# A change to a kernel

A Trainium2 kernel in raw Bass. Each change is traced through the code before it is run; then its result is given, and at the end why.

## The inputs

From the reference program:

~~~python
D_MODEL = 1024
BATCH = 1
SEQ = 512
DEPTH = 2
DEC_BATCH = 8
DEC_SEQ = 8
PAST_LEN = 2048
PAGE_SIZE = 128
HEAD_DIM = 64
N_HEADS = D_MODEL // HEAD_DIM
H_A = N_HEADS // 2
KVH_A = 2
G_A = H_A // KVH_A
H_B = N_HEADS - H_A
CMP_LEN = 32
CMP_STRIDE = 16
CMP_HIDDEN = 2 * HEAD_DIM
SEL_LEN = 64
SEL_TOP = 16
WIN_A = 512
DIL_CONFIGS = ((128, 1), (512, 4), (2048, 16))
WIN_B = 2048
D_FF = 4 * D_MODEL
BLOCK = 128
RMS_EPS = 1e-6
NEG = -1e30
FORCE = 1e9
SCALE = HEAD_DIM ** -0.5
SPLITS = (H_A * HEAD_DIM, 2 * KVH_A * HEAD_DIM, 2 * KVH_A * HEAD_DIM, 2 * KVH_A * HEAD_DIM,
          3 * H_A, H_B * HEAD_DIM, 2 * H_B * HEAD_DIM)
D_IN = sum(SPLITS)
kernel_name = 'nsa_dilated_hybrid_decode'
_drawn_inputs = setup_inputs
def setup_inputs(seed: int = 0) -> dict:
    key = jax.random.key(seed)
    ks = jax.random.split(key, 20)
    n_pages = PAST_LEN // PAGE_SIZE
    n_used = DEC_BATCH * n_pages
    n_pool = -(-(n_used * 5) // 4)
    nrm = jax.random.normal
    f32 = jnp.float32
    page_table = jax.random.permutation(ks[0], n_pool)[:n_used].reshape(DEC_BATCH, n_pages).astype(jnp.int32)
    return {
        'x_prompt': nrm(ks[1], (BATCH, SEQ, D_MODEL), f32),
        'x_sample': nrm(ks[2], (DEC_BATCH, DEC_SEQ, D_MODEL), f32),
        'cache_kv_cmp': nrm(ks[3], (DEPTH, n_pool, PAGE_SIZE, 2, KVH_A, HEAD_DIM), f32),
        'cache_kv_sel': nrm(ks[4], (DEPTH, n_pool, PAGE_SIZE, 2, KVH_A, HEAD_DIM), f32),
        'state_kv_win': nrm(ks[5], (DEPTH, DEC_BATCH, min(WIN_A, PAST_LEN), 2, KVH_A, HEAD_DIM), f32),
        'state_kv_dil': nrm(ks[6], (DEPTH, DEC_BATCH, min(WIN_B, PAST_LEN), 2, H_B, HEAD_DIM), f32),
        'page_table': page_table,
        'norm_attn': 1.0 + 0.02 * nrm(ks[7], (DEPTH, D_MODEL), f32),
        'w_in': nrm(ks[8], (DEPTH, D_MODEL, D_IN), f32) * D_MODEL ** -0.5,
        'cmp_pe': 0.1 * nrm(ks[9], (DEPTH, 2, CMP_LEN, HEAD_DIM), f32),
        'cmp_w1': nrm(ks[10], (DEPTH, 2, CMP_LEN, HEAD_DIM, CMP_HIDDEN), f32) * (CMP_LEN * HEAD_DIM) ** -0.5,
        'cmp_w2': nrm(ks[11], (DEPTH, 2, CMP_HIDDEN, HEAD_DIM), f32) * CMP_HIDDEN ** -0.5,
        'w_out': nrm(ks[12], (DEPTH, D_MODEL, D_MODEL), f32) * D_MODEL ** -0.5,
        'norm_mlp': 1.0 + 0.02 * nrm(ks[13], (DEPTH, D_MODEL), f32),
        'w_up': nrm(ks[14], (DEPTH, D_MODEL, D_FF), f32) * D_MODEL ** -0.5,
        'w_down': nrm(ks[15], (DEPTH, D_FF, D_MODEL), f32) * D_FF ** -0.5,
        'norm_final': 1.0 + 0.02 * nrm(ks[16], (D_MODEL,), f32),
    }
def setup_inputs(seed=0):
    import zlib
    import numpy as np
    out = dict(_drawn_inputs(seed))
    spreads = {}
    factors = {}
    for name, (base, spread) in spreads.items():
        noise = np.random.default_rng([zlib.crc32(name.encode()), seed]).standard_normal(out[name].shape)
        drawn = base * np.exp(spread * noise) if base else spread * noise
        out[name] = __import__('jax').numpy.asarray(drawn.astype(out[name].dtype))
    for name, factor in factors.items():
        out[name] = (out[name] * factor).astype(out[name].dtype)
    return out
~~~

## The kernel

This version passes the check below. Parts that the changes do not touch are left out, as marked.

~~~python
from contextlib import ExitStack
import concourse.bass as bass
import numpy as np
from concourse import mybir
F32 = mybir.dt.float32
I32 = mybir.dt.int32
ALU = mybir.AluOpType
ACT = mybir.ActivationFunctionType
X = mybir.AxisListType.X
ds = bass.ds
P = 128
D = 1024
# ... lines 13 to 15 left out
NB, NS = 8, 8
# ... lines 17 to 22 left out
NT = 5
# ... lines 24 to 26 left out
CH = 512
# ... lines 28 to 37 left out
NZ = len(Z_CHUNKS) * NT
NZT = 5 * NT
FIRST = ("ident", "mhalf", "all_ones")
STG = 4
# ... lines 42 to 46 left out
NU = len(UNITS)
# ... lines 48 to 52 left out
STEPS_L = ROUNDS * STEPS
TD_SD, TD_PTC, TD_PTW, TD_PTD, TD_PTS, TD_N = 0, 1, 2, 3, 4, 6
# ... lines 55 to 59 left out
EX_CMP, EX_WIN, EX_DIL, EX_SEL = 1, 2, 3, 4
ND_TILES, ND_A = 13, 5
# ... lines 62 to 133 left out
        self.sem, self.per, self.unit = ctx.enter_context(nc.semaphore(name)), per, unit
    def at(self, i, k):
        return i * (self.per * self.unit) + (k * self.unit + 1)
def build(nc, i, o):
    ctx = ExitStack()
    with ctx:
# ... lines 140 to 143 left out
        def ev(name, per):
            return Count(ctx, nc, name, per)
        const = {n: sb("c_" + n, *a.shape) for n, a in constants().items() if n in FIRST}
        packed, at = sb("constants", *shape_constants()["constants"].shape), 0
# ... lines 148 to 171 left out
        stat = sb("stat", P, 64)
# ... lines 173 to 203 left out
        kda, kdb = part(6656, ND_A, CH), part(9216, 4, CH)
# ... lines 205 to 221 left out
        ptw = part(stg_at + 1024, 5, 64)
        ptd = part(stg_at + 1344, 4, P)
# ... lines 224 to 237 left out
        bank = [ctx.enter_context(nc.psum_tensor(f"bank{n}", [P, 512], F32)) for n in range(8)]
        first_ld, c_ld = load_sem("first_constants_loaded", 0), load_sem("constants_loaded", 0)
# ... lines 240 to 244 left out
        x_tr, x_put, x_h = ev("rows_transposed", 2 * NT), ev("rows_kept", 2 * NT), ev("rows_gained", 2 * NT)
        sq, sq_pair, sq_add = ev("squares", 8), ev("squares_paired", 2), ev("squares_added", 3)
        n_sum, n_eps, n_pow = ev("norm_sums", 1), ev("norm_means", 1), ev("norm_powers", 1)
        n_rec, n_diag, n_scale = ev("norm_inverses", 1), ev("norm_diagonals", 1), ev("norm_scales", 2)
        h_rdy, w_gain = ev("gained", 16), ev("weights_gained", 16)
        z_mm = ev("z_products", NZ)
        z_stg = ev("z_staged", NZ)
# ... lines 252 to 254 left out
        g_exp = ev("gates_exp", NT)
# ... lines 256 to 261 left out
        z_out = [load_sem(f"z_stored{s}", slot_n[s]) for s in range(STG)]
# ... lines 263 to 268 left out
        hid_p, hexp_p, hdone_p = ev("prompt_hidden", 2), ev("prompt_hidden_exp", 2), ev("prompt_hidden_done", 2)
        kvc_p, kvc_pk = ev("prompt_compressed", 2), ev("prompt_compressed_kept", 2)
        a_s, a_sb, a_e = ev("scores", STEPS_L), ev("scores_biased", STEPS_L), ev("probs", STEPS_L)
        a_t, a_pt, a_o = ev("probs_transposed", STEPS_L), ev("probsT_kept", STEPS_L), ev("outputs", STEPS_L)
        a_acc = ev("outputs_added", STEPS_L)
        a_bias = ev("head_bias", 8)
        a_q = ev("pair_queries", 8)
        s_q, s_clear = ev("batch_queries", 1), ev("query_strips_cleared", 1)
        og_t, og_k = ev("pair_transposed", 8), ev("pair_kept", 8)
# ... lines 278 to 284 stand in the diff
        s_max = ev("sample_max", 2)
        s_bm = ev("selection_bias", 1)
        s_mask = ev("selection_mask", 1)
        s_gs = ev("group_sums_scaled", 1)
# ... lines 289 to 295 stand in the diff
        ch_h = ev("vector_order_hidden", 4)
        ch_l, ch_a, ch_s = ev("vector_order_layer", CH_L), ev("vector_order_prompt", CH_A), ev("vector_order_batch", CH_S)
        s_comb = ev("weights_combined", 4 * NU)
        ma_full, mb_full, mc_full = ev("bank_a_full", 2 * NU), ev("bank_b_full", 3 * NU), ev("bank_c_full", 2 * NU)
        m1_kept, m_taken = ev("m1_kept", NU), ev("unit_banks_taken", 6 * NU)
        x_add, acc_add, r_mul = ev("residual_added", 12 + 32), ev("blocks_added", 24), ev("blocks_scaled", 32)
        th_rdy, td_rdy = ev("h_combined", 20), ev("u_combined", 16)
        u_relu, u_sq = ev("u_relu", 16), ev("u_squared", 16)
        tail = ev("last_weights_used", 1)
        y_tr, y_kept = ev("final_transposed", 2 * NT), [ev(f"final_kept{n}", NT) for n in range(2)]
        fin_out = [load_sem(f"final_stored{n}", 1) for n in range(2)]
        win_out = load_sem("window_state_stored", 0)
        waits_taken_sp, waits_taken_act, waits_taken_pool, waits_taken_pe, waits_taken_dve = (
            ctx.enter_context(nc.semaphore(f"waits_taken_{e}")) for e in ("sp", "act", "pool", "pe", "dve"))
# ... lines 310 to 316 stand in the diff
            "vector": [cleared, x_h, sq_pair, sq_add, n_eps, n_rec, n_diag, z_te, g_rdy, sg_rdy, pb_rdy, xt_p, hdone_p, kvc_pk, a_sb, a_acc, a_bias, og_k,
                       td_used, sc_used, s_max, s_mask, s_gs, h_done, s_least, d_scaled, o_scaled, out_put, ch_l, ch_a, ch_s, ch_h, m_taken, x_add, acc_add, r_mul, th_rdy, td_rdy,
                       y_kept[0]],
        }
        def begin(eng, name):
# ... lines 322 to 331 left out
        def _(sp):
# ... lines 333 to 340 left out
            with sp.Fori(0, DEPTH) as l:
                L = ds(l, 1)
# ... lines 343 to 360 left out
                def load_prompt_chunks():
                    for t in range(4):
                        n = NT + t
                        sp.wait_ge(z_out[n % STG].sem, z_out[n % STG].at(l, store_at[n]))
# ... lines 365 to 386 left out
                def page_numbers(b):
                    return [sp.value_load(pages[0:1, ds(b * NPG + g, 1)], min_val=0, max_val=POOL - 1) for g in range(NPG)]
                def page_rows(page, g, cache, dst, sem):
                    sp.dma_start(dst[:, g, :], i[cache][L, ds(page, 1)].rearrange("o q p f -> (o q p) f")).then_inc(
                        sem.sem, 16)
                def of_batch(name, b):
                    return i[name][L, ds(b, 1)].rearrange("o q p g f -> (o q p) g f")
# ... lines 394 to 396 left out
                def load_selected(page):
                    for g in range(NPG):
                        page_rows(page[g], g, "cache_kv_sel", kvsel, sel_ld)
                def load_window(b):
                    sp.dma_start(kw_sb, of_batch("window_tiles", b)).then_inc(win_ld.sem, 16)
# ... lines 402 to 410 stand in the diff
                sp.wait_ge(z_mm.sem, z_mm.at(l, NT * 5))
                sp.sem_inc(waits_taken_sp, 1)
                page = page_numbers(0)
                load_raw(page, range(NPG))
                sp.wait_ge(z_mm.sem, z_mm.at(l, NT * 6))
                sp.sem_inc(waits_taken_sp, 1)
                load_selected(page)
                for s in range(STG):
                    sp.wait_ge(z_out[s].sem, z_out[s].at(l, slot_n[s]))
                    sp.sem_inc(waits_taken_sp, 1)
                sp.wait_ge(z_v.sem, z_v.at(l, 3 * NT))
                sp.wait_ge(z_tr.sem, z_tr.at(l, NZT))
                load_window(0)
                sp.wait_ge(og_k.sem, og_k.at(l, 8))
                load_dilated_k(0)
# ... lines 426 to 432 stand in the diff
                    load_raw(page, range(0, 9))
                    sp.wait_ge(td_full.sem, td_full.at(it, TD_SD + 1))
                    load_dilated_k(b + 1)
                    load_raw(page, range(9, NPG))
                    sp.wait_ge(win_pv.sem, win_pv.at(it, 1))
                    sp.wait_ge(od_full.sem, od_full.at(it, 1))
                    load_window(b + 1)
                    load_dilated_v(b + 1)
# ... lines 441 to 447 stand in the diff
                        sp.sem_inc(waits_taken_sp, 1)
                    elif n < WS:
                        sp.wait_ge(oa_full.sem, oa_full.at(l * NB + NB - 1, 1))
                    else:
# ... lines 452 to 459 left out
        def _(act):
            begin(act, "scalar")
            copy = nc.scalar.copy
            def values_before(n):
                return sum(z_kind(q)[0] in ("cs", "wg", "vb") for q in range(n))
            def squares(r, q, odd):
                for e in range(2):
                    if q >= 2:
                        act.wait_ge(sq_add.sem, sq_add.at(r, q - 1))
                    nc.scalar.activation(xsq[odd][:, q % 2, e, :], xT[:, q + 4 * e, :], ACT.Square,
                                         scale=D ** -0.5).then_inc(sq.sem, 1)
            def gain_of(n, k):
                return gains[:, ds(n, 1), k:k + 1].rearrange("p o k -> p (o k)")
            def gained(l, j):
                for n, (k, half) in enumerate(((j, 0), (4 + j, 1), (4 + j, 0), (j, 1))):
# ... lines 475 to 477 left out
                    nc.scalar.activation(hT[:, k, cols], xT[:, k, cols], ACT.Copy,
                                         scale=gain_of(l * 2 + 2, k)).then_inc(h_rdy.sem, 1)
            def gain_weights(l, u):
# ... lines 481 to 489 left out
                last.then_inc(w_gain.sem, 1)
            def keep_m1(l, u):
# ... lines 492 to 494 left out
                copy(m1_sb[:, u % 2, :], bank[3 * (u % 2)][:, 0:HALF]).then_inc(m1_kept.sem, 1)
            def out_rows(n, l):
                kind, t = z_kind(n)
                R, L = ROWS[t], ds(l, 1)
                s = stg[:, n % STG, :]
                def put(name, cols, lo=0, hi=None):
# ... lines 501 to 507 left out
                    act.dma_start(dst, s[0:R, cols[0]:cols[1]]).then_inc(z_out[n % STG].sem, 16)
# ... lines 509 to 517 left out
            def project(l):
                for n in range(NZ):
# ... lines 520 to 523 left out
                    if n >= STG:
                        act.wait_ge(z_tr.sem, z_tr.at(l, min(n - STG + 1, NZT)))
                        act.wait_ge(z_v.sem, z_v.at(l, values_before(n - STG + 1)))
                        act.wait_ge(z_out[n % STG].sem, z_out[n % STG].at(l, store_at[n - STG]))
# ... lines 528 to 531 left out
                    if kind == "qa":
                        nc.scalar.activation(
                            s.rearrange("p (g k d) -> p k g d", g=4, k=2),
                            z.rearrange("p (k g d) -> p k g d", g=4, k=2), ACT.Copy, scale=r).then_inc(
                                z_stg.sem, 1)
                    else:
                        nc.scalar.activation(s, z, ACT.Copy, scale=r).then_inc(z_stg.sem, 1)
                    if kind in ("qa", "qb"):
                        continue
                    act.wait_ge(z_stg.sem, z_stg.at(l, n + 1))
                    out_rows(n, l)
                    if kind == "wg":
                        nc.scalar.activation(gate[0:R, t, :], s[:, 256:280], ACT.Exp, scale=-1.0).then_inc(
                            g_exp.sem, 1)
            def prompt_steps(l, g, first, last, ends):
                for m in range(first, last):
                    n = g * STEPS + m
                    if m < STEPS or not ends:
                        w = step_keys(m % STEPS)
                        act.wait_ge(a_sb.sem, a_sb.at(l, n + 1))
                        nc.scalar.activation(
                            p_sb[:, m % 4, 0:w], p_sb[:, m % 4, 0:w], ACT.Exp, scale=-1.0,
                            bias=stat[:, 16 + m % 4:17 + m % 4], accum_out=stat[:, 32 + m % 8:33 + m % 8]).then_inc(
                            a_e.sem, 1)
                    if m >= 2 and (m - 2 < STEPS or not ends):
# ... lines 557 to 561 left out
                        copy(p_pt[0:R, m % 2, 0:cols], bank[2 + m % 2][0:R, 0:cols]).then_inc(a_pt.sem, 1)
            for t in range(NT):
                R = ROWS[t]
                for half in range(2):
                    act.wait_ge(x_tr.sem, x_tr.at(0, 2 * t + half + 1))
                    copy(xT[:, half * 4:half * 4 + 4, t * P:t * P + R],
                         bank[2 * (t % 2) + half][:].rearrange("p (j c) -> p j c", j=4)[:, :, 0:R]).then_inc(x_put.sem, 1)
            act.wait_ge(x_put.sem, x_put.at(0, 2 * NT))
            for q in range(4):
                squares(0, q, 0)
            act.sem_inc(h_rdy.sem, 16)
            act.dma_start(packed[:], i["constants"]).then_inc(c_ld.sem, 16)
            act.dma_start(pages[0:1, :], i["page_table"].rearrange("(o b) g -> o (b g)", o=1)).then_inc(c_ld.sem, 16)
            with act.Fori(0, DEPTH) as l:
                project(l)
                for s in range(2):
# ... lines 578 to 580 left out
                    nc.scalar.activation(he[:, 0:2 * NCK_P], bank[2 + s][:, 0:2 * NCK_P], ACT.Exp,
                                         scale=-1.0, bias=ncbias[:, s:s + 1]).then_inc(hexp_p.sem, 1)
# ... lines 583 to 586 left out
                def hidden_exp(it):
                    for s in range(2):
                        act.wait_ge(h_full.sem, h_full.at(it, s + 1))
                        act.wait_ge(h_done.sem, h_done.at(it, s))
                        nc.scalar.activation(
# ... lines 592 to 607 stand in the diff
                    act.wait_ge(td_full.sem, td_full.at(it, TD_PTS + 2))
# ... lines 609 to 617 stand in the diff
                        keep_m1(l, u + 1)
                    if kind == "up":
                        act.wait_ge(m_taken.sem, m_taken.at(l, 6 * u + 6))
                        v = uT[c % 2].rearrange("p (e q) t -> p q e t", e=2)[:, j]
                        n = 4 * c + j
                        nc.scalar.activation(v, v, ACT.Relu).then_inc(u_relu.sem, 1)
                        act.wait_ge(u_relu.sem, u_relu.at(l, n + 1))
                        nc.scalar.activation(v, v, ACT.Square).then_inc(u_sq.sem, 1)
# ... lines 626 to 636 left out
            for t in range(NT):
                R = ROWS[t]
                act.wait_ge(y_tr.sem, y_tr.at(0, 2 * t + 2))
                nc.scalar.activation(x_rows[0:R, t, CH:D], bank[2 * (t % 2) + 1][0:R, :], ACT.Copy,
                                     scale=stat[0:R, 8 + t:9 + t]).then_inc(y_kept[1].sem, 1)
                act.wait_ge(y_kept[1].sem, y_kept[1].at(0, t + 1))
                act.wait_ge(y_kept[0].sem, y_kept[0].at(0, t + 1))
                dst = o["y_p"][0, t * P:(t + 1) * P, :] if t < 4 else o["y_s"].rearrange("b t d -> (b t) d")
                act.dma_start(dst, x_rows[0:R, t, :]).then_inc(fin_out[t % 2].sem, 16)
            act.wait_ge(fin_out[0].sem, fin_out[0].at(0, 3))
            act.wait_ge(fin_out[1].sem, fin_out[1].at(0, 2))
            for s in range(STG):
                act.wait_ge(z_out[s].sem, z_out[s].at(DEPTH - 1, slot_n[s]))
        @block.gpsimd
        def _(pool):
# ... lines 652 to 657 left out
            def combine_weights(l, u):
# ... lines 659 to 661 left out
                if kind == "up":
                    pool.wait_ge(w_gain.sem, w_gain.at(l, 4 * c + j + 1))
# ... lines 664 to 675 left out
            with pool.Fori(0, DEPTH) as l:
                powers(l, l * 2)
                for n in range(NZ):
# ... lines 679 to 684 left out
                    pool.wait_ge(z_stg.sem, z_stg.at(l, n + 1))
                    pool.sem_inc(waits_taken_pool, 1)
                    nc.gpsimd.tensor_copy(dst, stg[0:R, n % STG, src:src + w]).then_inc(z_v.sem, 1)
                pool.wait_ge(c_ld.sem, c_ld.at(0, 2))
# ... lines 689 to 695 left out
                def dilated_pair(g):
                    nc.gpsimd.tensor_copy(p_k, kbT[:, ds(g, 1), :].rearrange("p o c -> p (o c)"))
                    queries(p_qd, qbT[:, ds(g, 1), :]).then_inc(a_q.sem, 1)
# ... lines 699 to 703 left out
                with pool.Fori(0, ROUNDS - 1) as g:
                    pool.wait_ge(a_s.sem, a_s.at(l, g * STEPS + STEPS_A))
                    queries(p_q, qaT[:, ds(g + 1, 1), :]).then_inc(a_q.sem, 1)
# ... lines 707 to 710 left out
                def batch_queries(b):
                    for a, block in ((0, 0), (0, 1), (0, 3), (1, 1), (1, 3), (2, 0)):
# ... lines 713 to 715 left out
                        nc.gpsimd.tensor_copy(to, qdb[:, :, ds(b, 1), 4 * half:4 * half + 4, :].rearrange(
                            "p q o t k -> p q (o t) k"))
                    nc.gpsimd.tensor_copy(q_s[:], qd[:, ds(b, 1), :].rearrange("p o r -> p (o r)")).then_inc(
# ... lines 719 to 735 left out
                with pool.Fori(0, NB - 1) as b:
# ... lines 737 to 739 left out
                    pool.wait_ge(td_full.sem, td_full.at(it, TD_SD + 1))
                    pool.sem_inc(waits_taken_pool, 1)
                    batch_queries(b + 1)
                    pool.wait_ge(s_exp.sem, s_exp.at(it, EX_SEL))
# ... lines 744 to 755 left out
        def _(pe):
            begin(pe, "tensor")
            mm, tr = nc.tensor.matmul, nc.tensor.transpose
            def rows_transposes():
                for t in range(NT):
                    R = ROWS[t]
                    pe.wait_ge(x_ld[t].sem, x_ld[t].at(0, 1))
                    for half in range(2):
                        if t >= 2:
                            pe.wait_ge(x_put.sem, x_put.at(0, 2 * (t - 2) + half + 1))
                            pe.sem_inc(waits_taken_pe, 1)
# ... lines 767 to 771 left out
            def norm_sums(r, odd, B):
                ones, S = const["all_ones"][:], B[:, 400:400 + NT]
                pe.wait_ge(sq_add.sem, sq_add.at(r, 3))
                pe.sem_inc(waits_taken_pe, 1)
                for e in range(3):
                    if e:
                        pe.wait_ge(sq.sem, sq.at(r, 6 + e))
                        pe.sem_inc(waits_taken_pe, 1)
# ... lines 780 to 784 left out
            def norm_scales(l):
                ones = const["all_ones"][:]
                pe.wait_ge(n_diag.sem, n_diag.at(l, 1))
                pe.sem_inc(waits_taken_pe, 1)
# ... lines 789 to 826 left out
            def unit(l, u):
# ... lines 828 to 832 left out
                if kind == "down" and j == 0:
                    pe.wait_ge(u_sq.sem, u_sq.at(l, 4 * c + 4))
                if kind == "up":
                    pe.wait_ge(w_gain.sem, w_gain.at(l, 4 * c + j + 1))
                    pe.sem_inc(waits_taken_pe, 1)
# ... lines 838 to 842 left out
                if u in (0, U_UP):
                    if u == U_UP:
                        pe.wait_ge(x_add.sem, x_add.at(l, 11))
                    pe.wait_ge(m1_kept.sem, m1_kept.at(l, u + 1))
# ... lines 847 to 852 left out
                pe.sem_inc(waits_taken_pe, 1)
# ... lines 854 to 859 left out
                if u not in (0, U_UP):
                    pe.wait_ge(m1_kept.sem, m1_kept.at(l, u + 1))
# ... lines 862 to 872 left out
            def z_transposes(l, n):
# ... lines 874 to 878 left out
                pe.wait_ge(z_stg.sem, z_stg.at(l, n + 1))
                if n >= 2:
                    pe.wait_ge(z_te.sem, z_te.at(l, n - 1))
                    pe.sem_inc(waits_taken_pe, 1)
# ... lines 883 to 886 left out
            def project(l):
                pe.wait_ge(h_rdy.sem, h_rdy.at(l, 15))
                for n in range(NZ + 1):
                    if n == 1:
                        norm_sums(l * 2, 0, bank[3])
                        pe.wait_ge(h_rdy.sem, h_rdy.at(l, 16))
                    if n < NZ:
# ... lines 894 to 897 left out
                        if n >= 2:
                            pe.wait_ge(z_stg.sem, z_stg.at(l, n - 1))
# ... lines 900 to 905 left out
            def chunk_transposes(l, s):
                n = NCK_P
                for j in range(4):
                    u = 4 * s + j
                    pe.wait_ge(xt_p.sem, xt_p.at(l, max(u - 1, 0)))
                    pe.sem_inc(waits_taken_pe, 1)
# ... lines 912 to 926 left out
            def step_scores(l, g, m):
# ... lines 928 to 932 left out
                if m == 0:
                    pe.wait_ge(a_q.sem, a_q.at(l, 2 * g + 1))
                    pe.sem_inc(waits_taken_pe, 1)
                if m == STEPS_A:
                    pe.wait_ge(a_q.sem, a_q.at(l, 2 * g + 2))
                    pe.sem_inc(waits_taken_pe, 1)
# ... lines 939 to 942 left out
            def step_transposes(l, g, m):
                n, w = g * STEPS + m, step_keys(m)
                pe.wait_ge(a_e.sem, a_e.at(l, n + 1))
                if not isinstance(n, int) or n >= 2:
                    pe.wait_ge(a_pt.sem, a_pt.at(l, n - 1))
# ... lines 948 to 953 left out
            def step_outputs(l, g, m):
                n, w = g * STEPS + m, step_keys(m)
                pe.wait_ge(a_pt.sem, a_pt.at(l, n + 1))
# ... lines 957 to 960 left out
                else:
                    for c in range(w // P):
                        v = (vst[:, c, (br - 1) * P:br * P] if m < STEPS_A else
                             vst[:, c, ds(256 + g * P, P)])
# ... lines 965 to 989 left out
            with pe.Fori(0, DEPTH) as l:
                project(l)
                pe.wait_ge(c_ld.sem, c_ld.at(0, 2))
# ... lines 993 to 1010 left out
                pe.sem_inc(waits_taken_pe, 1)
# ... lines 1012 to 1016 left out
                pe.sem_inc(waits_taken_pe, 1)
# ... lines 1018 to 1030 left out
                def batch(it, more):
                    pe.wait_ge(td_used.sem, td_used.at(it, 0))
                    pe.wait_ge(s_q.sem, s_q.at(it, 1))
                    pe.wait_ge(kda_ld.sem, kda_ld.at(it, 1))
                    S = bank[TD_SD % 2]
                    def dilated_scores(j, p):
                        tile = kdb[:, j - ND_A, :] if ND_A <= j < ND_A + 4 else kda[:, j % (ND_A + 4), :]
                        e, g = (0, 0) if j == 0 else (1, j - 1) if j < ND_A else (2, (j - ND_A) % 4)
                        late = j >= ND_A + 4
# ... lines 1040 to 1051 left out
                    dilated_class(1).then_inc(kda_used.sem, 1)
                    pe.wait_ge(kdb_ld.sem, kdb_ld.at(it, 1))
                    dilated_class(ND_A)
# ... lines 1055 to 1079 left out
                    pe.wait_ge(kda_ld.sem, kda_ld.at(it, 2))
                    dilated_class(ND_A + 4).then_inc(td_full.sem, 1)
                    B = bank[SC_BANK[SC_IMP]]
                    pe.wait_ge(s_gs.sem, s_gs.at(it, 1))
                    pe.sem_inc(waits_taken_pe, 1)
                    mm(B[:, 0:P], gs[:], s_c, start=True, stop=True).then_inc(sc_full.sem, 1)
                    pe.wait_ge(td_used.sem, td_used.at(it, max(TD_PTC - 1, 0)))
                    pe.sem_inc(waits_taken_pe, 1)
                    tr(bank[TD_PTC % 2][:, 0:64], s_c, ident[0:64, 0:64]).then_inc(td_full.sem, 1)
                    pe.wait_ge(sel_ld.sem, sel_ld.at(it, NPG))
                    for u in range(2):
                        pe.wait_ge(sc_used.sem, sc_used.at(it, (SC_NEW, SC_IMP)[u] + 1))
                        for h, rows in enumerate((low, high)):
                            last = mm(bank[SC_BANK[SC_SEL + u]][rows, :], q_a,
                                      kvsel[:, 8 * h + 4 * u:8 * h + 4 * u + 4, 0:128], start=True, stop=True,
# ... lines 1095 to 1101 stand in the diff
                        R = P if c < 4 else 64
# ... lines 1103 to 1116 stand in the diff
                            mm(bank[SC_BANK[SC_LEAST]][:, 0:1], const["other_half"][:], sm[:, 19:20], start=True,
                               stop=True).then_inc(sc_full.sem, 1)
                        e, g = (0, 0) if j == 0 else (1, j - 1) if j < ND_A else (2, (j - ND_A) % 4)
                        late = j >= ND_A + 4
                        M = P if e == 0 else 8 if e == 2 and not late else 16
                        at = 32 * g + (16 if late else 0)
                        mm(bank[7][32 * g:32 * g + M, :], ptd[:, e, at:at + M], vd[:, j, :], start=(j == 0), stop=False,
                           skip_group_check=True)
                    mm(bank[7][:], ptd[0:64, 3, :], vsm[:, 256:768], start=False, stop=True,
                       skip_group_check=True).then_inc(od_full.sem, 1)
                    pe.wait_ge(sc_used.sem, sc_used.at(it, 0))
                    O = bank[6][:, 0:P]
                    mm(O[low], ptc, vc, start=True, stop=True, skip_group_check=True)
                    for c in range(4):
                        mm(O[high], ptw[:, c, :], kw_sb[:, c, 128:256], start=(c == 0), stop=False, skip_group_check=True)
                    mm(O[high], ptw[0:64, 4, :], vsm[:, 128:256], start=False, stop=True,
# ... lines 1133 to 1140 stand in the diff
                        last.then_inc(td_full.sem, 1)
                    B = bank[SC_BANK[SC_SUM]]
                    tr(B[low, 64:P], s_sel[low, PAST // 2:PAST // 2 + 64], ident[low, 0:64])
                    mm(B[:, 0:1], const["both_halves"][:], stat[:, 31:32], start=True, stop=True,
                       skip_group_check=True).then_inc(sc_full.sem, 1)
                    if more:
                        pe.wait_ge(raw_ld.sem, raw_ld.at(it + 1, NPG))
                        compress(0, 0, 3)
# ... lines 1149 to 1155 stand in the diff
                            mm(O[rows], pts[:, c, rows], kvsel[:, 8 * h + c, 128:256], start=(c == 0),
                               stop=(c == 7 and h == 1), skip_group_check=True)
                    pe.wait_ge(sc_used.sem, sc_used.at(it, SC_SUM + 1))
                    pe.sem_inc(waits_taken_pe, 1)
                    mm(O[low], ptsn, vsm[:, 0:128], start=False, stop=True, skip_group_check=True).then_inc(oa_full.sem, 1)
# ... lines 1161 to 1180 left out
                with pe.Fori(0, NB - 1) as b:
                    batch(l * NB + b, True)
                batch(l * NB + NB - 1, False)
# ... lines 1184 to 1190 left out
            for t in range(NT):
                R = ROWS[t]
                pe.wait_ge(h_rdy.sem, h_rdy.at(DEPTH, 15 if t < 2 else 16))
                if t == 2:
                    norm_sums(2 * DEPTH, 0, bank[6])
                for half in range(2):
                    if t >= 2:
                        pe.wait_ge(y_kept[half].sem, y_kept[half].at(0, t - 1))
                        pe.sem_inc(waits_taken_pe, 1)
# ... lines 1200 to 1204 left out
        def _(dve):
# ... lines 1206 to 1213 left out
            def norm_means(r, B):
                S = B[:, 400:400 + NT]
                dve.wait_ge(n_sum.sem, n_sum.at(r, 1))
                dve.sem_inc(waits_taken_dve, 1)
                V.tensor_scalar(stat[:, 0:4], S[:, 0:4], EPS, None, ALU.add)
                V.tensor_scalar(stat[0:64, 4:5], S[0:64, 4:5], EPS, None, ALU.add).then_inc(n_eps.sem, 1)
            def norm_diagonal(l, r):
# ... lines 1221 to 1223 left out
                dve.sem_inc(waits_taken_dve, 1)
# ... lines 1225 to 1228 left out
            def add_squares(r, q, odd):
                if q == 3:
                    return
                dve.wait_ge(sq.sem, sq.at(r, 2 * q + 2))
# ... lines 1233 to 1236 left out
                dve.sem_inc(waits_taken_dve, 1)
# ... lines 1238 to 1240 left out
                dve.sem_inc(waits_taken_dve, 1)
                V.tensor_tensor(xsum[odd], xsum[odd], v, ALU.add).then_inc(sq_add.sem, 1)
            def combine_tokens(l, B, T, ready, first, q):
                b11, b12, b21, b22 = B[:, 0:4, 0:HALF], B[:, 0:4, HALF:TOK], B[:, 4:8, 0:HALF], B[:, 4:8, HALF:TOK]
                if q in (1, 3):
                    dve.wait_ge(ready.sem, ready.at(l, first + q))
                    dve.sem_inc(waits_taken_dve, 1)
                one, two = ((b12, b11), (b22, T[:, 0]), (b22, b12), (b21, T[:, 1]))[q]
                V.tensor_tensor(T[:, q], one, two, ALU.subtract).then_inc(ready.sem, 1)
            def combine_tile(l, j):
                b11, b12, b21, b22 = xT[:, j, 0:HALF], xT[:, j, HALF:TOK], xT[:, 4 + j, 0:HALF], xT[:, 4 + j, HALF:TOK]
                dve.wait_ge(x_add.sem, x_add.at(l, 3 * j + 3))
                for q, (one, two) in enumerate(((b12, b11), (b22, t_d[:, 0, j]), (b22, b12), (b21, t_d[:, 1, j]))):
                    if q in (1, 3):
                        dve.wait_ge(th_rdy.sem, th_rdy.at(l, 4 + 4 * j + q))
                        dve.sem_inc(waits_taken_dve, 1)
# ... lines 1257 to 1262 left out
            def taken(l, u, n):
                dve.wait_ge(m_taken.sem, m_taken.at(l, 6 * u + n))
                dve.sem_inc(waits_taken_dve, 1)
            def take_first(l, u):
# ... lines 1267 to 1269 left out
                dve.wait_ge(m1_kept.sem, m1_kept.at(l, u + 1))
                dve.wait_ge(mb_full.sem, mb_full.at(l, 3 * u + 1))
                dve.sem_inc(waits_taken_dve, 1)
                V.tensor_tensor(m16, B_, m1, ALU.add).then_inc(m_taken.sem, 1)
                dve.wait_ge(ma_full.sem, ma_full.at(l, 2 * u + 2))
                dve.sem_inc(waits_taken_dve, 1)
# ... lines 1276 to 1285 left out
                dve.sem_inc(waits_taken_dve, 1)
                V.tensor_tensor(m167, B_, m1, ALU.add).then_inc(m_taken.sem, 1)
            def take_rest(l, u):
# ... lines 1289 to 1296 left out
                def add(n, v):
# ... lines 1298 to 1306 left out
                    if c == 2 and n:
                        v = acc
                        dve.wait_ge(acc_add.sem, acc_add.at(l, 12 + 3 * j + n))
                        dve.sem_inc(waits_taken_dve, 1)
# ... lines 1311 to 1314 left out
                    dve.sem_inc(waits_taken_dve, 1)
# ... lines 1316 to 1321 left out
                dve.sem_inc(waits_taken_dve, 1)
# ... lines 1323 to 1327 left out
                dve.sem_inc(waits_taken_dve, 1)
# ... lines 1329 to 1333 left out
                dve.sem_inc(waits_taken_dve, 1)
# ... lines 1335 to 1374 left out
            def sparse_bias(g):
                for k in range(2):
                    slope = slopes[:, ds(8 * k + g * 2, 1)]
# ... lines 1378 to 1380 left out
            def dilated_bias(g):
                for k in range(2):
                    last = V.scalar_tensor_tensor(p_biasd[:, k, :], const["nd"][:], slopes[:, ds(g * 4 + (2 * k + 1), 1)],
                                                  const["lnb"][:], ALU.mult, ALU.add)
                last.then_inc(a_bias.sem, 1)
            def step_bias(l, g, m):
# ... lines 1387 to 1400 left out
                dve.sem_inc(waits_taken_dve, 1)
                V.tensor_tensor_reduce(p_sb[:, m % 4, 0:w], bank[m % 2][:, 0:w], bias, -1.0, BIG,
                                       ALU.add, ALU.min, stat[:, 16 + m % 4:17 + m % 4]).then_inc(a_sb.sem, 1)
            def step_add(l, g, m, order):
# ... lines 1405 to 1412 left out
                else:
                    dst, br = og[:, t, k * HD:(k + 1) * HD], a_step(m)[1]
                    gt = gate[:, t, ds(g * 3 + (12 * k + br), 1)]
# ... lines 1416 to 1425 left out
            def prompt_steps(l, g, first, last, ends):
                order = Order(ch_a, l, g * (2 * STEPS_A + STEPS_D))
                for m in range(first, last):
# ... lines 1429 to 1440 left out
                    if m == STEPS_A + 7:
                        dve.wait_ge(og_t.sem, og_t.at(l, 2 * g + 1))
                        V.tensor_copy(hT[:, ds(g, 1), 0:SEQ].rearrange("p o c -> p (o c)"), bank[6][:]).then_inc(
                            og_k.sem, 1)
                dve.wait_ge(og_t.sem, og_t.at(l, 2 * g + 2))
                V.tensor_copy(hT[:, ds(g + 4, 1), 0:SEQ].rearrange("p o c -> p (o c)"), bank[7][:]).then_inc(
# ... lines 1447 to 1455 left out
            for t in range(NT):
                R = ROWS[t]
                for half in range(2):
                    dve.wait_ge(x_put.sem, x_put.at(0, 2 * t + half + 1))
# ... lines 1460 to 1465 left out
            with dve.Fori(0, DEPTH) as l:
# ... lines 1467 to 1470 left out
                dve.wait_ge(g_exp.sem, g_exp.at(l, NT))
# ... lines 1472 to 1477 left out
                dve.wait_ge(c_ld.sem, c_ld.at(0, 2))
# ... lines 1479 to 1494 left out
                for s in range(2):
                    dve.wait_ge(hexp_p.sem, hexp_p.at(l, s + 1))
# ... lines 1497 to 1510 left out
                dve.sem_inc(waits_taken_dve, 1)
# ... lines 1512 to 1518 left out
                def hidden_batch(it):
                    horder = Order(ch_h, it)
                    for s in range(2):
                        dve.wait_ge(s_hexp.sem, s_hexp.at(it, s + 1))
# ... lines 1523 to 1532 left out
                def batch(b):
                    it = l * NB + b
                    order = Order(ch_s, it)
                    new, put = ds(b * 64, 64), ds(b * NS + SEQ, NS)
# ... lines 1537 to 1542 left out
                    def small(n):
                        dve.wait_ge(sc_full.sem, sc_full.at(it, n + 1))
                        dve.sem_inc(waits_taken_dve, 1)
                        return bank[SC_BANK[n]]
                    def step(last):
                        last.then_inc(order.sem, 1)
                        dve.wait_ge(order.sem, order.next())
                        dve.sem_inc(waits_taken_dve, 1)
# ... lines 1551 to 1555 left out
                    dve.wait_ge(s_exp.sem, s_exp.at(it, EX_CMP))
# ... lines 1557 to 1564 left out
                    dve.wait_ge(td_full.sem, td_full.at(it, TD_SD + 1))
                    dve.sem_inc(waits_taken_dve, 1)
                    negated(s_d[:, 0:384], bank[TD_SD % 2][:, 0:384], const["b_dil"][:], sm[:, 24:25])
                    step(new_scores(s_d[:, 384:448], bank[TD_SD % 2][:, 384:448], const["nb_newd"][:, new], sm[:, 25:26]))
                    V.tensor_reduce(stat[:, 26:27], sm[:, 24:26], X, ALU.min).then_inc(td_used.sem, 1)
# ... lines 1570 to 1576 left out
                    step(V.match_replace(sc_c, top, sc_b, NEG))
                    step(V.max(top, sc_c))
                    step(V.match_replace(sc_b, top, sc_c, NEG))
                    V.tensor_scalar(stat[low, 32:48], sc_b[low, 0:16], NEG / 2, NEG, ALU.is_gt, ALU.mult)
                    V.tensor_scalar(stat[high, 32:48], sc_b[high, 16:32], NEG / 2, NEG, ALU.is_gt, ALU.mult).then_inc(
# ... lines 1582 to 1595 stand in the diff
                    for u in range(2):
                        cols = slice(u * 512, (u + 1) * 512)
                        negated(s_sel[:, cols], small(SC_SEL + u)[:], biasm[:, cols], sm[:, 16 + u:17 + u]).then_inc(
                            sc_used.sem, 1)
                    dve.wait_ge(sc_used.sem, sc_used.at(it, SC_SEL + 2))
                    V.tensor_reduce(sm[:, 19:20], sm[:, 16:19], X, ALU.min).then_inc(s_least.sem, 1)
                    V.tensor_tensor(sm[:, 26:27], sm[:, 9:10], sgate[:, ds(b, 1), 0], ALU.mult)
# ... lines 1603 to 1612 left out
                    dve.sem_inc(waits_taken_dve, 1)
# ... lines 1614 to 1618 left out
                    dve.sem_inc(waits_taken_dve, 1)
                    own_rows(0, bank[6][:, 0:P], sm[:, 26:27])
                    dve.wait_ge(td_full.sem, td_full.at(it, TD_PTS + 1))
                    dve.sem_inc(waits_taken_dve, 1)
                    V.tensor_copy(pts[:, 0:4, :].rearrange("p c r -> p (c r)"), bank[TD_PTS % 2][:]).then_inc(td_used.sem, 1)
# ... lines 1624 to 1627 left out
                    dve.sem_inc(waits_taken_dve, 1)
                    step(V.tensor_tensor(sm[:, 27:28], sm[:, 10:11], sgate[:, ds(b, 1), 1], ALU.mult))
                    dve.wait_ge(oa_full.sem, oa_full.at(it, 1))
                    dve.sem_inc(waits_taken_dve, 1)
# ... lines 1632 to 1639 left out
                with dve.Fori(0, NB - 1) as b:
                    batch(b)
                    hidden_batch(l * NB + b + 1)
                batch(NB - 1)
# ... lines 1644 to 1646 left out
                for u, (kind, c, j) in enumerate(UNITS):
# ... lines 1648 to 1658 left out
                    if kind == "up" and c >= 1 or kind == "down" and c == 2:
                        of = c - 1 if kind == "up" else 3
                        if j == 0:
                            dve.wait_ge(u_sq.sem, u_sq.at(l, 4 * of + 4))
# ... lines 1663 to 1667 left out
            dve.sem_inc(waits_taken_dve, 1)
            for t in range(NT):
                R = ROWS[t]
                dve.wait_ge(y_tr.sem, y_tr.at(0, 2 * t + 1))
                V.tensor_scalar(x_rows[0:R, t, 0:CH], bank[2 * (t % 2)][0:R, :], stat[0:R, 8 + t:9 + t], None,
                                ALU.mult).then_inc(y_kept[0].sem, 1)
def laid_out(inputs):
# ... lines 1675 to 1710 left out
    put["dilated_k"] = tiles[..., 0, :, :].reshape(DEPTH, NB, P, ND_TILES, 4, 2, HD).transpose(
# ... lines 1712 to 1734 left out
~~~

## The check

Each version is built for the chip and then run in the instruction-level simulator with its race detector on. The run must end, and the outputs must be finite and agree with the reference within bounds. A version can fail by a data race, a semaphore race, a deadlock, NaN or inf, wrong values, a read of memory that it has not written, or a refusal by the build. The simulator fills memory that was never written with NaN and refuses most reads of bytes that still belong to an earlier tile. The race detector takes semaphore waits and drains, with what follows from them, as order. Queue order serves between TensorE's matmuls and transposes, except in the row-tile case below; on another engine it does not order a compute instruction's write after an earlier compute instruction's read, whatever the distance. It also counts as data races, when nothing orders them, two engines on one PSUM bank and 32-partition quadrant, reads included; two matmuls from different row tiles of one tiling mode into one bank and quadrant; and two Pool instructions in which different Q7 cores both read or both write the same 16 partitions, the cores being counted from each operand's start partition. A wait on an engine's compute instruction covers its earlier compute instructions. Most reads of SBUF or PSUM bytes last written under another tensor's name are refused, padding included.

## Change 1, to the kernel above

~~~diff
--- before.py
+++ after.py
@@ -278,7 +278,7 @@
         sel_ld, win_ld = load_sem("selected_loaded", NPG), load_sem("window_loaded", 1)
         kda_ld, kdb_ld = load_sem("dilated_ka_loaded", 2), load_sem("dilated_kb_loaded", 1)
         vd_ld = load_sem("dilated_v_loaded", 1)
-        td_full, td_used = ev("bank01_full", TD_N), ev("bank01_used", TD_N - 1)
+        td_full, td_used = ev("bank01_full", TD_N), ev("bank01_used", 3)
         sc_full, sc_used = ev("small_banks_full", SC_N), ev("small_banks_used", SC_N)
         h_full, s_hexp, h_done = ev("hidden_full", 2), ev("hidden_exp", 2), ev("hidden_done", 2)
         s_exp = ev("sample_probs", 4)
@@ -289,7 +289,7 @@
         s_least, s_pad = ev("half_max", 1), ev("selected_padded", 1)
         d_scaled, o_scaled = ev("dilated_out_scaled", 1), ev("sparse_out_scaled", 2)
         oa_full, od_full = ev("sparse_out", 1), ev("dilated_out", 1)
-        pts_act = ev("selected_probs_kept", 1)
+        pts_act, ptk_act = ev("selected_probs_kept", 1), ev("window_dilated_probs_kept", 2)
         out_put = ev("sample_out_kept", 1)
         win_pv = ev("window_out", 1)
         kda_used = ev("dilated_ka_used", 1)
@@ -310,7 +310,7 @@
         by_engine = {
             "sync": [first_ld, *x_ld, gain_ld, comp_ld, *w_ld, *u_ld, copies, raw_p, raw_ld, sel_ld,
                      win_ld, kda_ld, kdb_ld, vd_ld, win_out],
-            "scalar": [c_ld, x_put, sq, h_rdy, w_gain, m1_kept, z_stg, g_exp, hexp_p, a_e, a_pt, s_hexp, s_exp, pts_act, u_relu, u_sq, y_kept[1], *z_out, *fin_out],
+            "scalar": [c_ld, x_put, sq, h_rdy, w_gain, m1_kept, z_stg, g_exp, hexp_p, a_e, a_pt, s_hexp, s_exp, pts_act, ptk_act, u_relu, u_sq, y_kept[1], *z_out, *fin_out],
             "gpsimd": [n_pow, z_v, s_bm, s_comb, a_q, s_q, s_clear, s_pad],
             "tensor": [x_tr, n_sum, n_scale, z_mm, z_tr, sg_mm, ct_p, hid_p, kvc_p, a_s, a_t, a_o, og_t, td_full,
                        h_full, sc_full, oa_full, od_full, ma_full, mb_full, mc_full, tail, y_tr, win_pv, kda_used],
@@ -402,9 +402,6 @@
                 def load_dilated_k(b):
                     sp.dma_start(kda, of_batch("dilated_k", b)[:, 0:ND_A, :]).then_inc(kda_ld.sem, 16)
                     sp.dma_start(kdb, of_batch("dilated_k", b)[:, ND_A:ND_A + 4, :]).then_inc(kdb_ld.sem, 16)
-                def load_dilated_k_rest(b):
-                    sp.wait_ge(kda_used.sem, kda_used.at(l * NB + b, 1))
-                    sp.dma_start(kda[:, 0:4, :], of_batch("dilated_k", b)[:, ND_A + 4:, :]).then_inc(kda_ld.sem, 16)
                 def load_dilated_v(b):
                     sp.dma_start(vd, of_batch("dilated_v", b)).then_inc(vd_ld.sem, 16)
                 sp.wait_ge(c_ld.sem, c_ld.at(0, 2))
@@ -426,7 +423,6 @@
                 load_dilated_v(0)
                 with sp.Fori(0, NB - 1) as b:
                     it = l * NB + b
-                    load_dilated_k_rest(b)
                     page = page_numbers(b + 1)
                     sp.wait_ge(h_full.sem, h_full.at(it, 2))
                     sp.sem_inc(waits_taken_sp, 1)
@@ -441,7 +437,6 @@
                     sp.wait_ge(oa_full.sem, oa_full.at(it, 1))
                     sp.sem_inc(waits_taken_sp, 1)
                     load_selected(page)
-                load_dilated_k_rest(NB - 1)
                 for n in range(NU):
                     if n < 2:
                         sp.wait_ge(h_full.sem, h_full.at(l * NB + NB - 1, 2))
@@ -592,16 +587,28 @@
                             he.rearrange("p (k n) -> p k n", k=2),
                             bank[HID_BANK[s]][:, 0:258].rearrange("p (k n) -> p k n", k=2)[:, :, 1:129],
                             ACT.Exp, scale=-1.0, bias=ncbias[:, s:s + 1]).then_inc(s_hexp.sem, 1)
-                def batch(it):
+                def batch(b):
+                    it = l * NB + b
                     def probs(scores, n, rows):
                         nc.scalar.activation(scores, scores, ACT.Exp, scale=-1.0, bias=stat[rows, 23 + n:24 + n],
                                              accum_out=stat[rows, 27 + n:28 + n]).then_inc(s_exp.sem, 1)
+                    act.wait_ge(kda_used.sem, kda_used.at(it, 1))
+                    act.dma_start(kda[:, 0:4, :], i["dilated_k"][ds(l, 1), ds(b, 1), :, ND_A + 4:, :].rearrange(
+                        "o q p g f -> (o q p) g f")).then_inc(kda_ld.sem, 16)
                     act.wait_ge(sc_used.sem, sc_used.at(it, SC_S + 1))
                     probs(s_c, 1, low)
                     act.wait_ge(s_max.sem, s_max.at(it, 1))
                     probs(s_win, 1, high)
                     act.wait_ge(td_used.sem, td_used.at(it, TD_SD + 1))
                     probs(s_d, 3, slice(0, P))
+                    act.wait_ge(td_full.sem, td_full.at(it, TD_PTW + 1))
+                    B = bank[TD_PTW % 2]
+                    copy(ptw[:, 0:4, :].rearrange("p c r -> p (c r)"), B[:, 0:256])
+                    copy(ptw[0:64, 4, :], B[0:64, 256:320]).then_inc(ptk_act.sem, 1)
+                    act.wait_ge(td_full.sem, td_full.at(it, TD_PTD + 1))
+                    B = bank[TD_PTD % 2]
+                    copy(ptd[:, 0:3, :].rearrange("p e r -> p (e r)"), B[:, 0:384])
+                    copy(ptd[0:64, 3, :], B[0:64, 384:512]).then_inc(ptk_act.sem, 1)
                     act.wait_ge(s_pad.sem, s_pad.at(it, 1))
                     act.wait_ge(s_max.sem, s_max.at(it, 2))
                     probs(s_sel, 4, slice(0, P))
@@ -609,9 +616,9 @@
                     copy(pts[:, 4:8, :].rearrange("p c r -> p (c r)"), bank[(TD_PTS + 1) % 2][:]).then_inc(pts_act.sem, 1)
                 hidden_exp(l * NB)
                 with act.Fori(0, NB - 1) as b:
-                    batch(l * NB + b)
+                    batch(b)
                     hidden_exp(l * NB + b + 1)
-                batch(l * NB + NB - 1)
+                batch(NB - 1)
                 keep_m1(l, 0)
                 for u, (kind, c, j) in enumerate(UNITS):
                     if u + 1 < NU and u + 1 != U_UP:
@@ -1095,7 +1102,7 @@
                                       skip_group_check=True)
                         last.then_inc(sc_full.sem, 1)
                     pe.wait_ge(s_exp.sem, s_exp.at(it, EX_WIN))
-                    pe.wait_ge(td_used.sem, td_used.at(it, max(TD_PTW - 1, 0)))
+                    pe.wait_ge(td_used.sem, td_used.at(it, 1))
                     pe.sem_inc(waits_taken_pe, 1)
                     B = bank[TD_PTW % 2]
                     for c in range(5):
@@ -1103,14 +1110,14 @@
                         last = tr(B[0:R, c * 64:(c + 1) * 64], s_win[:, c * P:c * P + R], ident[high, 64:P])
                     last.then_inc(td_full.sem, 1)
                     pe.wait_ge(s_exp.sem, s_exp.at(it, EX_DIL))
-                    pe.wait_ge(td_used.sem, td_used.at(it, max(TD_PTD - 1, 0)))
+                    pe.wait_ge(td_used.sem, td_used.at(it, 2))
                     B = bank[TD_PTD % 2]
                     for e in range(4):
                         R = 64 if e == 3 else P
                         last = tr(B[0:R, e * P:(e + 1) * P], s_d[:, e * P:e * P + R], ident[:])
                     last.then_inc(td_full.sem, 1)
                     pe.wait_ge(vd_ld.sem, vd_ld.at(it, 1))
-                    pe.wait_ge(td_used.sem, td_used.at(it, TD_PTD + 1))
+                    pe.wait_ge(ptk_act.sem, ptk_act.at(it, 2))
                     for j in range(ND_TILES):
                         if j == ND_A:
                             pe.wait_ge(s_least.sem, s_least.at(it, 1))
@@ -1133,8 +1140,6 @@
                         skip_group_check=True).then_inc(win_pv.sem, 1)
                     pe.wait_ge(s_exp.sem, s_exp.at(it, EX_SEL))
                     for u in range(2):
-                        pe.wait_ge(td_used.sem, td_used.at(it, TD_PTD + u))
-                        pe.sem_inc(waits_taken_pe, 1)
                         B = bank[(TD_PTS + u) % 2]
                         for c in range(4):
                             last = tr(B[:, c * P:(c + 1) * P], s_sel[:, (4 * u + c) * P:(4 * u + c + 1) * P], ident[:])
@@ -1149,7 +1154,7 @@
                     O = bank[3][:, 0:P]
                     for c in range(8):
                         if c == 0:
-                            pe.wait_ge(td_used.sem, td_used.at(it, TD_PTS + 1))
+                            pe.wait_ge(td_used.sem, td_used.at(it, 3))
                         if c == 4:
                             pe.wait_ge(pts_act.sem, pts_act.at(it, 1))
                         for h, rows in enumerate((low, high)):
@@ -1582,14 +1587,8 @@
                         s_mask.sem, 1)
                     dve.wait_ge(td_full.sem, td_full.at(it, TD_PTC + 1))
                     V.tensor_copy(ptc, bank[TD_PTC % 2][:, 0:64]).then_inc(td_used.sem, 1)
-                    dve.wait_ge(td_full.sem, td_full.at(it, TD_PTW + 1))
-                    B = bank[TD_PTW % 2]
-                    V.tensor_copy(ptw[:, 0:4, :].rearrange("p c r -> p (c r)"), B[:, 0:256])
-                    V.tensor_copy(ptw[0:64, 4, :], B[0:64, 256:320]).then_inc(td_used.sem, 1)
-                    dve.wait_ge(td_full.sem, td_full.at(it, TD_PTD + 1))
-                    B = bank[TD_PTD % 2]
-                    V.tensor_copy(ptd[:, 0:3, :].rearrange("p e r -> p (e r)"), B[:, 0:384])
-                    V.tensor_copy(ptd[0:64, 3, :], B[0:64, 384:512]).then_inc(td_used.sem, 1)
+                    dve.wait_ge(s_exp.sem, s_exp.at(it, EX_DIL))
+                    dve.sem_inc(waits_taken_dve, 1)
                     V.reciprocal(sm[:, 9:10], stat[:, 28:29])
                     step(V.reciprocal(sm[:, 15:16], stat[:, 30:31]))
                     dve.wait_ge(s_bm.sem, s_bm.at(it, 1))
~~~

### Trace

1. Hunks, in order.
- `td_used` goes from `TD_N - 1` = 5 to 3 increments per batch.
- A new `ptk_act` (2 per batch) is made and put in the "scalar" list.
- SP loses `load_dilated_k_rest` and both its calls, each with a wait on `kda_used`.
- ACT's `batch` takes `b`. It issues the rest load into `kda[:, 0:4, :]`, and copies `ptw` (bank 0) and `ptd` (bank 1).
- PE: the PTW wait is now literal 1, PTD literal 2, and the dilated products wait on `ptk_act` 2. The two waits before the PTS transposes go, and the `pts` wait becomes 3.
- DVE drops both copies and their two `td_full` waits, and gains a wait on `s_exp` `EX_DIL`.

2. The numbering of `td_used`. The DVE increments left are SD (`V.tensor_reduce(stat[:, 26:27]...)`), PTC (`V.tensor_copy(ptc, ...)`) and PTS (`V.tensor_copy(pts[:, 0:4...)`), which is three. `at(i, k)` gives 3i + k + 1. Batch 0: SD is met at 2, PTC at 3, PTS at 4. Batch 7: 23, 24, 25. Readers: ACT uses `TD_SD + 1` = 1, PE's PTC uses max(0, 0) = 0, PTW 1, PTD 2, `pts` 3, and the batch start `at(it, 0)`, all of the batch before. Every printed use agrees with 3. A use in unprinted lines cannot be judged.

3. Banks 0 and 1 through one batch. Bank 0: SD is written by PE and read by DVE, then PTW waits for `td_used` 1. Bank 1: PTC is read by DVE, then PTD waits for `td_used` 2. ACT reads bank 0 after `td_full` 3 and bank 1 after `td_full` 4. Can PE be writing bank 0 while ACT reads PTW? After PTW, PE writes bank 1 (PTD), then stops at `pe.wait_ge(ptk_act.sem, ptk_act.at(it, 2))`. DVE's PTC read of bank 1 may overlap ACT's PTW read of bank 0, which are different banks. ACT reads PTD only after PE passed `td_used` 2, so DVE has left bank 1.

4. Is PTS safe without its two waits? Formerly u = 0 needed PTW kept and u = 1 needed PTD kept. PE has already taken `ptk_act` 2 earlier in the same batch. The increments sit on the second copy of each pair, and a wait covers ACT's earlier copy. Both banks are therefore free before any PTS transpose. The next batch's SD into bank 0 waits for `td_used` `at(it, 0)`, after DVE's PTS read. Its PTC into bank 1 follows PE's own wait on `pts_act`. There is no bank conflict here.

5. The `ptw` and `ptd` bytes. Both lie over the staging area (`stg_at + 1024`, `+ 1344`). On batch 0 of a layer, could ACT overwrite staging that a `z_out` store still reads? SP waits for every `z_out`, for `z_v` and `z_tr`, then issues `load_window(0)`. The window scores behind `s_win` need `win_ld`, although the printed lines show that PE wait nowhere. In any case the dilated loads come later on SP, and `pe.wait_ge(kda_ld.sem, kda_ld.at(it, 1))` precedes `td_full` 1 and 3. ACT is thus ordered after all those readers. On batch 1, ACT's `td_full` 3 wait covers PE's batch 0 reads of `ptw` and `ptd`. The repeated ACT write is ordered through PE too. In the next layer ACT writes staging after taking `td_full` 6 of batch 7, which follows PE's dilated and window products.

6. Does PE read complete data? `ptw[0:64, 4, :]` and `ptd[0:64, 3, :]` are filled on 64 rows and the products use `[0:64]`. Shapes: 4 x 64 = 256 columns, 256:320, 3 x 128 = 384, 384:512. ScalarE may read PSUM and write SBUF in fp32, so the operands are legal. `ptc` still comes from DVE and PE has taken `td_used` 2 before reading it.

7. The rest load. Before, SP issued it after `kda_used`; now ACT does, after the same count. PE raises `kda_used` on `dilated_class(1)`, so tiles 0 to 4 have been read. The load writes slots 0 to 3, and late tiles j = 9..12 read slot j % 9 = 0..3 after `kda_ld` 2. SP's next `load_dilated_k(b + 1)` waits for `td_full` 1, raised after that wait, so ACT's DMA has landed. The source slice keeps [128, 4, 512] and the two leading axes have size 1. For the last batch `b` is the integer 7.

8. Can two queues make `kda_ld` ambiguous? Counts for batch 0: SP brings 16 (wait 17), ACT 16 more (wait 33). ACT's increment cannot come before PE took 17, because `kda_used` follows it. SP's batch 1 increment cannot come before PE took 33. The Trainium skill, on DMA semaphores, warns that two transfers in flight on one semaphore can fill each other's count; these never are. The semaphore is listed under "sync", but ACT's first increment follows SP's own increment through PE, so whatever `begin` does for SP precedes it.

9. What ordering did SP lose? `load_raw(page, range(0, 9))` now follows only `h_full` `at(it, 2)`, which marks the readers of the raw pages as done. For the units n < 2 the printed guard is also `h_full` of batch 7. Could slots 0 and 1 hold something live until `kda_used` of batch 7? Their addresses are in left out lines; nothing printed shows such an overlap. The other units below `WS` wait for `oa_full`, which PE raises after `kda_used` in the same batch.

10. DVE with fewer waits. `V.reciprocal` reads `stat[:, 28:29]` (n = 1, both halves) and `stat[:, 30:31]` (n = 3). `s_exp` 3 covers `probs` for s_c, s_win and s_d. DVE may now write `s_sel` while PE transposes `s_win` or `s_d`; these are separately named buffers whose placement is unprinted. The next batch's DVE writes to `s_win` and `s_d` follow `td_full` `TD_PTS + 1`, which covers those transposes. Bank 7's first product formerly sat behind DVE's PTD copy; only the moved copies lay between that and PTC, so `td_used` 2 carries the same DVE history.

11. Is there a cycle? ACT batch 0: `kda_used` needs PE's first classes, which need `s_q`, SP's load and `td_used` 0. None of these needs a later ACT instruction. For batch 1, `hidden_exp` precedes `batch` on ACT, so PE's hidden work is not held. ACT then does three exps. `td_full` 3 needs `EX_WIN`, already issued, and DVE's `sc_used` through `SC_IMP + 1`, which of ACT's exps needs only `EX_CMP`. `td_full` 4 needs `EX_DIL`, already issued, and DVE's PTC copy. DVE then waits for `EX_DIL`, whose inputs it has already given. ACT gives `ptk_act` 2, PE runs the products and the SC_LEAST matmul at j = 5, DVE raises `s_max` 2, and ACT does `s_sel`. Batch 7 is the same without `hidden_exp`. The chain closes.

12. Weighing. No fault was found on the printed lines. The riskiest new access is ACT's read of banks 0 and 1 against the PTS transposes whose waits vanished; `pe.wait_ge(ptk_act.sem, ptk_act.at(it, 2))` closes it. What remains is unprinted: buffer placement behind SP's lost `kda_used` wait and the DVE's lost `td_full` waits, and any unseen `td_used` count. If one of those bites, a data race would be the likeliest form. The forecast is a pass.

Verdict before the run: it passes the check (chance of passing: 82 in 100).

### Result

The version passed the check. It also gave the right result on a Trainium2 chip.

## Why change 1 passed

A near version failed with a data race:

~~~text
RaceCondition: Single-core race (core 0)
READ(stat) without proper synchronization with prior op WRITE(stat) which is Activation instruction #343, but this READ is only synchronized with Activation instructions through #342.
Prior Instruction I-2623 : ACT Activation wait:S[sample_max]>=R[Activation_tmp_2620] out=[dt.float32@zone_set+1419392:[[21900, 64], [1, 576]], dt.float32@stat_set+4124:[[64, 64], [1, 1]]] in=[dt.float32@zone_set+1419392:[[21900, 64], [1, 576]], dt.float32@stat_set+4120:[[64, 64], [1, 1]], -1, 0] func=ActivationFunctionType.Exp  update:S[sample_probs]++1
[cut]
~~~

From that version to this one:

~~~diff
--- before.py
+++ after.py
@@ -1588,4 +1588,6 @@
                     dve.wait_ge(td_full.sem, td_full.at(it, TD_PTC + 1))
                     V.tensor_copy(ptc, bank[TD_PTC % 2][:, 0:64]).then_inc(td_used.sem, 1)
+                    dve.wait_ge(s_exp.sem, s_exp.at(it, EX_DIL))
+                    dve.sem_inc(waits_taken_dve, 1)
                     V.reciprocal(sm[:, 9:10], stat[:, 28:29])
                     step(V.reciprocal(sm[:, 15:16], stat[:, 30:31]))
~~~

The easiest place to break was DVE's `V.reciprocal(sm[:, 9:10], stat[:, 28:29])`. ACT writes column 28 twice: `probs(s_c, 1, low)` and `probs(s_win, 1, high)`. Column 30 comes from `probs(s_d, 3, ...)`. Before the change, DVE's waits on `td_full` `TD_PTW + 1` and `TD_PTD + 1` covered this, because PE had taken `EX_WIN` and `EX_DIL` before those transposes. They left with the copies. `dve.wait_ge(s_exp.sem, s_exp.at(it, EX_DIL))` now takes their place and covers all three exps.

The near version lacks exactly that wait and its `sem_inc`. Its message names ACT's exp over 64 rows of 576 columns, output at `stat` offset 4124 = 64 × 64 + 28: the high half of column 28, the window sum. The remaining wait, `TD_PTC + 1`, precedes PE's waits on `EX_WIN` and `EX_DIL`, and the DVE's own earlier wait on `s_exp` reaches only `EX_CMP`; this fits "only synchronized with Activation instructions through #342". The message does not name the reader; it is likely the first reciprocal. The `stat[:, 30:31]` read was likely exposed as well (not run).

The deciding rule is the check's: waits and what follows from them give order. The code supplies the chain.

Removing the PTS waits is safe too: PE takes `ptk_act` 2 earlier in the batch.

The trace in hindsight. The forecast was right. Step 10 decided the case: it tied `stat[:, 28:29]` and `stat[:, 30:31]` to the exps and closed them with `s_exp` 3. It did not say that the dropped `td_full` waits had carried this order, and step 12 ranked the PTS transposes as the riskiest access instead. The recount agrees: `td_used` 23, 24, 25 in batch 7, `kda_ld` waits 17 and 33, slots 0 to 3 for tiles 9 to 12.

Steps 5, 9 and 10 rested partly on left-out lines: the window load's PE wait, the slot addresses behind SP's lost `kda_used` wait, and the placement of `s_sel`, `s_win` and `s_d`. The pass settles these for the simulator's check.

To carry over. When a copy moves to another engine and its wait goes with it, list the later reads on the old engine that this wait also ordered, such as accumulator outputs in `stat`, and find a printed wait for each.
